# A change to a kernel

A Trainium2 kernel in raw Bass. Each change is traced through the code before it is run; then its result is given, and at the end why.

## The inputs

From the reference program:

~~~python
D_MODEL = 1024
BATCH = 1
SEQ = 1024
DEPTH = 2
GRID_W = 64
CTX_LEN = 256
HEAD_DIM = 64
ROPE_THETA = 10000.0
ROPE_PAIRS_PER_AXIS = HEAD_DIM // 4
QBLOCK = 128
WINDOW = 128
A_HEADS = 8
A_KV_HEADS = 2
B_HEADS = 4
B_V_DIM = 2 * HEAD_DIM
C_HEADS = 8
C_KV_HEADS = 2
N_BRANCHES = 3
A_WIDTH = A_HEADS * HEAD_DIM
B_WIDTH = B_HEADS * B_V_DIM
C_WIDTH = C_HEADS * HEAD_DIM
Q_SIZES = (A_HEADS * HEAD_DIM, B_HEADS * 2 * HEAD_DIM, C_HEADS * HEAD_DIM, N_BRANCHES * D_MODEL)
KV_SIZES = (A_KV_HEADS * HEAD_DIM, A_KV_HEADS * HEAD_DIM, B_HEADS * 2 * HEAD_DIM, B_HEADS * B_V_DIM,
            C_KV_HEADS * HEAD_DIM, C_KV_HEADS * HEAD_DIM)
Q_COLS = sum(Q_SIZES)
IN_COLS = Q_COLS + sum(KV_SIZES)
N_GROUPS = 4
EXPERTS_PER_GROUP = 8
N_EXPERTS = N_GROUPS * EXPERTS_PER_GROUP
TOP_K = 2
EXPERT_HIDDEN = D_MODEL // 2
N_MOD = 6
EPS = 1e-6
NEG_INF = -1e30
kernel_name = "hybrid_diffusion_backbone_ctx_prefix"
~~~

The reference program's inputs, by name, type and shape:

~~~text
x: float32 [1, 1024, 1024]
c: float32 [1, 1024]
ctx: float32 [1, 256, 1024]
c_ctx: float32 [1024]
w_ada: float32 [2, 1024, 6144]
b_ada: float32 [2, 6144]
w_in: float32 [2, 1024, 6144]
a_qnorm: float32 [2, 64]
a_knorm: float32 [2, 64]
b_qnorm: float32 [2, 64]
b_knorm: float32 [2, 64]
c_qnorm: float32 [2, 64]
c_knorm: float32 [2, 64]
lambda_q1: float32 [2, 64]
lambda_k1: float32 [2, 64]
lambda_q2: float32 [2, 64]
lambda_k2: float32 [2, 64]
b_subln: float32 [2, 128]
c_sink: float32 [2, 8]
w_branch_a: float32 [2, 512, 1024]
w_branch_b: float32 [2, 512, 1024]
w_branch_c: float32 [2, 512, 1024]
w_out: float32 [2, 1024, 1024]
w_router_group: float32 [2, 1024, 4]
w_router_expert: float32 [2, 1024, 32]
w_exp_gate: float32 [2, 32, 1024, 512]
w_exp_up: float32 [2, 32, 1024, 512]
w_exp_down: float32 [2, 32, 512, 1024]
~~~

## The kernel

This version passes the check below. Parts that the changes do not touch are left out, as marked.

~~~python
from collections import namedtuple
from contextlib import ExitStack
import math
import numpy as np
import concourse.bass as bass
from concourse import mybir
P = 128
F32 = mybir.dt.float32
F32R = mybir.dt.float32r
BF16 = mybir.dt.bfloat16
I32 = mybir.dt.int32
U32 = mybir.dt.uint32
# ... lines 13 to 16 left out
DEPTH, D, SEQ, CTX = 2, 1024, 1024, 256
T = SEQ + CTX
NT, NL = T // P, SEQ // P
# ... lines 20 to 34 left out
    def __init__(self, sem, slots=0, unit=1):
        self.sem, self.slots, self.unit = sem, slots, unit
    def done(self, g):
        return (g + (1 + self.slots)) * self.unit
# ... lines 39 to 44 left out
def take_waits(eng, taken):
    eng.sem_inc(taken.sem, 1)
class Stage:
    whole_kernel = None
# ... lines 49 to 53 left out
    def sb(self, name, shape, dt=F32, ctx=None):
        return (ctx or self.ctx).enter_context(self.nc.sbuf_tensor(f"{self.name}_{name}", shape, dt))
    def ps(self, name, shape, ctx=None):
        return (ctx or self.ctx).enter_context(self.nc.psum_tensor(f"{self.name}_{name}", shape, F32))
    def sem(self, name):
        s = self.ctx.enter_context(self.nc.semaphore(f"{self.name}_{name}"))
        self.sems.append(s)
        return s
    def event(self, name, slots=0):
        return Event(self.sem(name), slots)
    def dma(self, name, slots=0):
        return Event(self.sem(name), slots, 16)
    def pool_dma(self, name):
        return Event(Stage.whole_kernel.enter_context(self.nc.semaphore(f"{self.name}_{name}")), 0, 16)
# ... lines 68 to 81 left out
def stage_modulation(nc, io, scr):
    COLS, STRIPS = 2 * D, 4
    with Stage(nc, "modulation") as st:
# ... lines 85 to 94 left out
        stored, row_stored = st.dma("mod_stored"), st.dma("silu_stored")
        done, add = st.event("mod_products"), st.event("mod_bias_added")
        with nc.Block() as block:
# ... lines 98 to 103 left out
            def _(act):
# ... lines 105 to 115 left out
                for j in range(STRIPS):
                    act.dma_start(scr["mod"][0, :, j * 512:(j + 1) * 512], row[32 * j:32 * j + 2, :]
                                  ).then_inc(stored.sem, 16)
                act.wait_ge(row_stored.sem, row_stored.done(0))
                act.wait_ge(stored.sem, stored.done(STRIPS - 1))
# ... lines 121 to 136 left out
def mod_rows(scr, l, j, dst, eng):
    return eng.dma_start(dst, scr["mod"][l, :, j * D:(j + 1) * D].partition_broadcast(P))
def stream_rows(io, scr, l, t):
    if l:
        return scr["x2"][ds(t * P, P), :]
# ... lines 142 to 154 stand in the diff
    KP = KD // PIECES
    SWEEPS, VALUES = 6, 5
    w_raw = [ahead.rows[:, b * D:(b + 1) * D].rearrange("p (k n) -> p k n", k=KP) for b in range(RAWS)]
    w_split = [ahead.wide[:, a:a + 2 * D].rearrange("p (c k n) -> p c k n", c=2, k=KP)
               for a in (6 * D, 8 * D, 0, 2 * D, 4 * D)] + [sb("w_split", [P, 2, KP, COLS], F32R)]
    table = sb("rope_table", [P, TABLES, NL + 1, 2, HD])
    rope = sb("rope", [P, NL + 1, 2, HD])
# ... lines 162 to 164 left out
    by_cos = [sb(f"by_cos{b}", [P, COLS]) for b in range(2)]
    turned = [sb(f"turned{b}", [P, COLS]) for b in range(2)]
# ... lines 167 to 172 stand in the diff
    v_staged = [x_square[:, b * COLS:(b + 1) * COLS] for b in range(2)]
    n_stat = sb("norm_stat", [P, 2, 4])
    acc_h = [st.ps(f"hT_acc{b}", [P, D], inner) for b in range(2)]
    const_in, rows_in = st.dma("ident_loaded"), st.dma("mod_rows_loaded")
    x_in = [st.dma(f"x_loaded{b}") for b in range(RING)]
# ... lines 178 to 180 left out
    acc = [st.ps(f"proj_acc{b}", [P, COLS], inner) for b in range(2)]
    turn = [st.ps(f"turn_acc{b}", [P, COLS], inner) for b in range(2)]
    raw_in = [st.dma(f"w_in_loaded{b}") for b in range(RAWS)]
    tab_in, more_in, hT_out = st.dma("rope_loaded"), st.dma("gains_loaded"), st.dma("hT_stored")
    tab, w_hi, w_lo, used = (st.event("rope_tables"), st.event("w_hi"), st.event("w_lo"),
                             st.event("early_piece_used"))
    mm, sq, ss, ms, rt, rs = (st.event("projected"), st.event("head_squares"), st.event("head_sums"),
# ... lines 188 to 193 stand in the diff
    v_out = [st.dma(f"values_stored{b}") for b in range(2)]
    KINDS = ("b_knorm", "a_qnorm", "b_qnorm", "c_qnorm", "a_knorm", "c_knorm")
    PAIR0 = (PAIR_BK, PAIR_AQ, PAIR_BQ, PAIR_CQ, PAIR_AK)
    n_steps = [nq if 1 <= p <= 3 else NT for p in range(SWEEPS)]
# ... lines 198 to 208 left out
    def table_of(slot, t, which, n):
        return table[:, slot, min(t, NL), which, :].unsqueeze(1).to_broadcast([P, n, HD])
    w_in = io["w_heads"][l].rearrange("(k p) n -> p k n", p=P)
    with nc.Block() as block:
        @block.sync
        def _(sp):
            def load_rows(who):
                for j in range(2):
                    sp.dma_start(rows[:, j, :], scr["mod"][l, who, j * D:(j + 1) * D].partition_broadcast(P)
                                 ).then_inc(rows_in.sem, 16)
# ... lines 219 to 225 stand in the diff
                    sp.wait_ge(w_lo.sem, w_lo.done(n - RAWS))
                sp.dma_start(w_raw[n % RAWS][:, :, :], w_in[:, q * KP:(q + 1) * KP, p * COLS:(p + 1) * COLS]
                             ).then_inc(raw_in[n % RAWS].sem, 16)
            def store_hT(part, k):
                sp.dma_start(scr["hT"][part, :, k:k + 2, :], hT[:, part, k:k + 2, :].bitcast(F32)
# ... lines 231 to 247 left out
            def load_first_head():
                for b in range(2):
                    sp.wait_ge(qk_out[b].sem, qk_out[b].done((n_heads + 1 - b) // 2 - 1))
                    sp.wait_ge(v_out[b].sem, v_out[b].done(NT // 2 - 1))
# ... lines 252 to 265 left out
            sp.dma_start(ident[:, :], io["k_ident"]).then_inc(const_in.sem, 16)
# ... lines 267 to 274 left out
            for p in range(SWEEPS):
                for s in range(n_steps[p]):
                    g = first[p] + s
                    if p == 0:
                        if s + RING < NT:
                            load_x(s + RING)
                        if s == NL - 2:
                            sp.wait_ge(nhd.sem, nhd.done(NL - 1))
                            load_rows(1)
                    if p == 1 and s < KD:
                        if s == 0:
                            sp.wait_ge(nlo.sem, nlo.done(NT - 1))
                        store_hT(s // (KD // 2), s % (KD // 2) * 2)
                    if p + 1 < SWEEPS and s in (1, 2, 6, 7):
                        load(p + 1, (1, 2, 6, 7).index(s))
# ... lines 290 to 298 left out
            for b in range(2):
                sp.wait_ge(qk_out[b].sem, qk_out[b].done((n_heads + 1 - b) // 2 - 1))
                sp.wait_ge(v_out[b].sem, v_out[b].done(NT - 1))
        @block.scalar
        def _(act):
            def split(p, q):
                n = p * PIECES + q
                act.wait_ge(raw_in[n % RAWS].sem, raw_in[n % RAWS].done(n // RAWS))
                if n >= SLOTS:
                    if q < 2:
# ... lines 309 to 314 stand in the diff
                n = heads_of(p) // 2
                act.wait_ge(tr.sem, tr.done(g))
                if g >= 2:
# ... lines 318 to 326 stand in the diff
                act.activation(n_stat[:, b, 2:3], n_stat[:, b, 1:2], ACT.Sqrt).then_inc(nrt.sem, 1)
            def norm_hi(t):
# ... lines 329 to 340 stand in the diff
                    if p == 0:
                        if s + 2 < NT:
                            norm(s + 2)
# ... lines 344 to 351 stand in the diff
                    act.wait_ge(mm.sem, mm.done(g))
                    if g < n_heads:
# ... lines 354 to 363 left out
                    if g < n_heads:
                        n = heads_of(p)
                        act.wait_ge(ms.sem, ms.done(g))
# ... lines 367 to 372 stand in the diff
                n = p * PIECES + q
                dve.wait_ge(w_hi.sem, w_hi.done(n))
                dve.tensor_tensor(w_split[n % SLOTS][:, 1, :, :], w_raw[n % RAWS][:, :, :],
                                  w_split[n % SLOTS][:, 0, :, :].bitcast(F32), ALU.subtract).then_inc(w_lo.sem, 1)
            def heads_lo(g):
                (p, _), b = where(g), g % 2
                n = heads_of(p) // 2
# ... lines 380 to 385 stand in the diff
                    dve.wait_ge(rows_in.sem, rows_in.done(2 * (t // NL) + 1))
                    dve.tensor_scalar(rows[:, 1, :], rows[:, 1, :], 1.0, None, ALU.add).then_inc(plus1.sem, 1)
                    dve.wait_ge(plus1.sem, plus1.done(t // NL))
                dve.wait_ge(nsq.sem, nsq.done(t))
                dve.tensor_scalar(n_stat[:, b, 1:2], n_stat[:, b, 0:1], 1.0 / D, EPS, ALU.mult, ALU.add
                                  ).then_inc(nms.sem, 1)
# ... lines 392 to 397 stand in the diff
                dve.tensor_tensor(x[:, :], x[:, :], rows[:, 0, :], ALU.add).then_inc(nhd.sem, 1)
            def norm_lo(t):
                dve.wait_ge(nhi.sem, nhi.done(t))
# ... lines 401 to 412 stand in the diff
                    if p == 0:
                        if s + 2 < NT:
# ... lines 415 to 423 stand in the diff
                    if g < n_heads:
# ... lines 425 to 453 left out
        def _(pool):
            TABLE_PARTS = ((0, 0, 0, HD), (1, 0, HD // 2, HD // 2), (1, HD // 2, 0, HD // 2))
            def make_table(n, part):
# ... lines 457 to 460 left out
                pool.tensor_tensor(table[:, n % TABLES, :, which, d0:d0 + w], rope[:, :, which, d0:d0 + w],
                                   gain[:, n, g0:g0 + w].unsqueeze(1).to_broadcast([P, NL + 1, w]), ALU.mult
                                   ).then_inc(tab.sem, 1)
            def rotate(g):
# ... lines 465 to 469 left out
                take_waits(pool, taken)
                for h0, h1, _, slot in kinds(p):
                    for half_ in range(2):
                        src = heads(normed[b], h0, h1)[:, :, (1 - half_) * 32:(1 - half_) * 32 + 32]
                        o = pool.tensor_tensor(heads(turned[b], h0, h1)[:, :, half_ * 32:half_ * 32 + 32], src,
# ... lines 475 to 478 left out
                pool.wait_ge(cs.sem, cs.done(g))
# ... lines 480 to 494 stand in the diff
                            if TABLE_AT[p, s - part] == 1 and part == 0:
# ... lines 496 to 498 left out
        def _(pe):
            PASSES = ((0, 0), (0, 1), (1, 0))
            def transposes(g):
# ... lines 502 to 505 left out
                for j in range(heads_of(p) // 2):
                    m = pe.transpose(turn[b][:, j * P:(j + 1) * P], turned[b][:, j * P:(j + 1) * P], ident[:, :])
                m.then_inc(tr.sem, 1)
            def norm_transposes(t):
# ... lines 510 to 512 left out
                for k in range(KD):
                    m = pe.transpose(acc_h[t % 2][:, k * P:(k + 1) * P], xh[t % RING][:, k * P:(k + 1) * P], ident[:, :])
# ... lines 515 to 567 left out
def attend_gqa(nc, io, scr, l, nq, st, shared, banded, first=None, before_it=None, ahead=None):
# ... lines 569 to 571 left out
    ident, keys, queries, values, probs, probsT, out, stat, scores, acc, halves, halves_out = (
# ... lines 573 to 614 left out
    def gpsimd(pool):
        if clear_results:
            pool.memset(zeros[:, :], 0.0).then_inc(zeroed.sem, 1)
            pool.wait_ge(zeroed.sem, zeroed.done(0))
            with pool.Fori(NE, MAX_JOBS) as j:
                pool.dma_start(scr["ye"][ds(j * P, P), :], zeros[:, :]).then_inc(cleared.sem, 16)
# ... lines 621 to 657 left out
    def sync(sp, after_first=None):
# ... lines 659 to 766 left out
    def vector(dve):
# ... lines 768 to 821 left out
        if banded:
            dve.wait_ge(band_in.sem, band_in.done(1))
            dve.tensor_copy(ident_r[:, :], ident[:, :]).then_inc(const_split.sem, 1)
# ... lines 825 to 827 left out
        else:
            dve.wait_ge(const_in.sem, const_in.done(0))
            dve.tensor_tensor(halves[:, :], ident[:, 0:HD], ident[:, HD:P], ALU.add).then_inc(halves_ready.sem, 1)
# ... lines 831 to 840 left out
def attend_b(nc, io, scr, l, nq, st, shared, before_it, ahead):
    NH, VD = 4, 2 * HD
    ident = shared.ident
# ... lines 844 to 867 left out
    taken = st.event("pool_waits_taken")
# ... lines 869 to 1068 left out
    def gpsimd(pool):
        def body(n):
            for s in range(nq):
                g, k, a, w = n * nq + s, s % 2, steps[s].n // 2 * P, steps[s].n * P
                pool.wait_ge(cf.sem, cf.done(g * 3 + 2))
                take_waits(pool, taken)
# ... lines 1075 to 1077 left out
                pool.tensor_tensor(p0[k][:, a:w], p0[k][:, a:w], p1[k][:, a:w], ALU.add
                                   ).then_inc(df.sem, 1)
# ... lines 1080 to 1086 stand in the diff
        rows = layer.enter_context(nc.sbuf_tensor(f"ahead{l}_rows", [P, 4 * T], F32))
        out_in = [dma(f"w_out_loaded{b}") for b in range(4)]
        with ExitStack() as both:
# ... lines 1090 to 1103 stand in the diff
        sp.wait_ge(a.y_out[head].sem, a.y_out[head].done(3))
    sp.wait_ge(b.y_out.sem, b.y_out.done(3))
# ... lines 1106 to 1112 left out
def first_values(ahead):
    return ahead.rows[:, 0:NT * HD].rearrange("p (t n) -> p t n", n=HD)
def ahead_hT(ahead):
    return ahead.wide[:, 0:2 * KD * 512].rearrange("p (c k n) -> p c k n", c=2, k=KD)
def ahead_weights(ahead, b):
    return ahead.rows[:, b * MERGE_ROWS:(b + 1) * MERGE_ROWS]
def load_ahead(io, scr, l, b_last, ahead, sp):
    sp.wait_ge(b_last.yd.sem, b_last.yd.done(b_last.last))
    for half in range(2):
        sp.dma_start(ahead_hT(ahead)[:, half, :, :].bitcast(F32), scr["hT"][half, :, :, 0:512]
# ... lines 1123 to 1126 left out
def stage_attend(nc, io, scr, l, nq, ahead, early):
    with Stage(nc, f"attend{l}") as st:
# ... lines 1129 to 1138 left out
        with nc.Block() as block:
            @block.sync
            def _(sp):
                sp.dma_start(shared.ident[:, :], io["k_ident"]).then_inc(shared.const_in.sem, 16)
# ... lines 1143 to 1168 left out
class RestOfModulation:
    RING, PER = 2, 4
    def __init__(self, io, scr, l, st, spare):
        self.io, self.scr, self.l = io, scr, l
# ... lines 1173 to 1183 left out
        self.turned, self.copied, self.stored = st.event("mod_turned"), st.event("mod_copied"), st.dma("mod_stored")
# ... lines 1185 to 1217 left out
        done = n0 * self.whos + b * 2 * self.whos
# ... lines 1219 to 1237 left out
    def copy_rows(self, act, turn):
# ... lines 1239 to 1242 left out
        for l, who, a, b, source, row in self.stores():
            act.dma_start(self.scr["mod"][l, who, a * D:b * D].rearrange("(j p) -> j p", p=P),
                          self.out[row:row + (b - a) * KD, source, :]).then_inc(self.stored.sem, 16)
# ... lines 1246 to 1249 left out
    def wait_stored(self, act):
        act.wait_ge(self.stored.sem, self.stored.done(len(self.stores()) - 1))
def stage_merge(nc, io, scr, l, nq, ahead, early):
    KB = 4
    YK = 3 * KB
    KU = KD + KB
    chunks = [(0, 4), (4, 4)] + ([(8, 2)] if nq > NL else [])
    UC = 3 * KD
    with Stage(nc, f"merge{l}") as st:
        ident = early.ident
        hT = ahead_hT(ahead)
# ... lines 1261 to 1267 left out
        w_split = [st.sb(f"w_split{b}", [P, 2, KU, P], F32R) for b in range(3)]
# ... lines 1269 to 1277 left out
        out_rows, out_in = ahead.rows, ahead.out_in
# ... lines 1279 to 1314 left out
        with nc.Block() as block:
            @block.sync
            def _(sp):
# ... lines 1318 to 1331 left out
                def body(c, f):
# ... lines 1333 to 1339 left out
                    if isinstance(f, int) and f == KD - 1 and c + 1 == len(chunks):
                        sp.wait_ge(wl.sem, wl.done(unit(c, f, 2)))
                        for k in range(4):
                            sp.dma_start(out_rows[:, k * D:(k + 1) * D], io["w_out"][l, k * P:(k + 1) * P, :]
                                         ).then_inc(out_in[k].sem, 16)
# ... lines 1345 to 1359 left out
            def _(act):
                def split(c, f, b):
                    if c < len(chunks):
                        act.wait_ge(w_in[b].sem, w_in[b].done(f + c * KD))
                        if later(unit(c, f, b), 3):
                            act.wait_ge(mb.sem, mb.done(unit(c, f, b) - 3))
                        act.copy(w_split[b][:, 0, :, :], w_raw[b][:, :, :]).then_inc(wh.sem, 1)
# ... lines 1367 to 1421 left out
            def _(dve):
                def split(c, f, b):
                    if c < len(chunks):
                        dve.wait_ge(wh.sem, wh.done(unit(c, f, b)))
                        dve.tensor_tensor(w_split[b][:, 1, :, :], w_raw[b][:, :, :],
                                          w_split[b][:, 0, :, :].bitcast(F32), ALU.subtract).then_inc(wl.sem, 1)
# ... lines 1428 to 1516 left out
            def _(pe):
# ... lines 1518 to 1550 left out
                def first_body(c):
# ... lines 1552 to 1565 left out
                    if rest.ends(c, 0):
                        rest.turn(pe, turn, ident)
                    for b in range(3):
                        branch(c, 0, b)
                def body(c, f):
# ... lines 1571 to 1573 left out
                    if rest.ends(c, f):
                        rest.turn(pe, turn, ident)
# ... lines 1576 to 1582 left out
N_ROUTE = NG + NE
C_PICK4, C_PICK32, C_TILE, C_JOB = 0, 4, 36, 46
# ... lines 1585 to 1591 stand in the diff
        more_jobs = st.sb("more_jobs", [1, 1], I32)
        r = Routing(
            st.sb("small", [P, N_SMALL]), st.sb("token", [P, NT], I32),
# ... lines 1595 to 1601 stand in the diff
            raw_in = [[st.dma(f"raw_{n}{half}_loaded") for half in range(2)] for n in ("gate", "up", "down")]
            with ExitStack() as inner:
                output_and_route(nc, io, scr, l, nq, st, inner, ident, r, scat, raw, raw_in, rows, out_in)
            raw.append(st.sb("raw_down", [P, 2, 2048], F32, weights))
            gate = st.sb("gate_rows", [P, 2, D], F32, weights)
            gate_in, x1_in = st.dma("gate_loaded"), [st.dma(f"x1_loaded{n}") for n in range(3)]
            x1 = [raw[t // 4][:, t // 2 % 2, t % 2 * D:(t % 2 + 1) * D] for t in range(nq)]
# ... lines 1609 to 1614 stand in the diff
    def sb(name, shape, dt=F32):
        return st.sb(name, shape, dt, inner)
    RAW = 4
    w_raw = [rows[:, b * D:(b + 1) * D] for b in range(RAW)]
# ... lines 1619 to 1625 left out
    hT = [sb(f"hT_tile{b}", [P, KD, P]) for b in range(2)]
    square = sb("square", [P, D])
    stat = sb("norm_stat", [P, 2, 4])
    acc = [st.ps(f"out_acc{b}", [P, D], inner) for b in range(2)]
    acc_t = st.ps("hT_acc", [P, D], inner)
    lg = [st.ps(f"logit_acc{b}", [P, 512], inner) for b in range(2)]
    RANK, TOTAL = slice(64, 64 + NE), slice(128, 128 + NE)
    zeros = sb("zeros", [P, NE * T // P], I32)
# ... lines 1634 to 1646 left out
    m_in, x_in = ([st.dma(f"{n}{b}") for b in range(2)] for n in ("mT_loaded", "x_loaded"))
# ... lines 1648 to 1659 left out
    with nc.Block() as block:
        @block.sync
        def _(sp):
            def load(p, b):
# ... lines 1664 to 1671 left out
                sp.dma_start(x[b][:, :], stream_rows(io, scr, l, t)).then_inc(x_in[b].sem, 16)
# ... lines 1673 to 1681 left out
            sp.dma_start(ident[:, :], io["k_ident"]).then_inc(const_in.sem, 16)
# ... lines 1683 to 1697 left out
        def _(pool):
            def scatter(t):
                pool.wait_ge(rb.sem, rb.done(t * NB + NB - 1))
                for c in range(2):
                    pool.indirect_dma_start(
                        out=scr["token_of"], out_offset=bass.IndirectOffsetOnAxis(
                            ap=row_first[:, t, c:c + 1].bitcast(U32), axis=0),
                        in_=r.token[:, t:t + 1], in_offset=None).then_inc(scat.sem, 16)
# ... lines 1706 to 1725 left out
        def _(act):
            def copy(t, b):
# ... lines 1728 to 1730 left out
                act.copy(hT[b][:, :, :], acc_t[:, :].rearrange("p (k n) -> p k n", k=KD)).then_inc(cp.sem, 1)
            def body(p, who):
                for b in range(2):
# ... lines 1734 to 1737 left out
                    act.dma_start(scr["x1"][ds(t * P, P), :], o[b][:, :]).then_inc(x1_out[b].sem, 16)
# ... lines 1739 to 1753 left out
        def _(dve):
# ... lines 1755 to 1813 left out
            def body(p, who):
                for b in range(2):
# ... lines 1816 to 1821 left out
                    dve.wait_ge(x_in[b].sem, x_in[b].done(p))
# ... lines 1823 to 1928 left out
def expert_half(io, l, e, n, half):
    w = io[("w_exp_gate", "w_exp_up", "w_exp_down")[n]]
    rows = w.shape[2] // 2
    return w[l, e, half * rows:(half + 1) * rows, :].rearrange("o (k p) n -> p (o k) n", p=P)
def run_experts(nc, io, scr, l, nq, st, inner, ident, jobs, starts, more_jobs, r, scat, raw, raw_in,
                gate, gate_in, x1, x1_in, rows):
    def sb(name, shape, dt=F32):
        return st.sb(name, shape, dt, inner)
    HK = EH // P
# ... lines 1938 to 1940 left out
    index = sb("index", [P, 1], I32)
# ... lines 1942 to 1944 left out
    hT = sb("hiddenT", [P, 2, HK, P], F32R)
# ... lines 1946 to 1949 left out
    i_in, x_in = st.pool_dma("index_loaded"), st.pool_dma("rows_gathered")
# ... lines 1951 to 1955 left out
    taken, ended = st.event("pool_waits_taken"), st.event("result_waits_taken")
# ... lines 1957 to 1959 left out
    xt, xh, xl, gm, um, dm, sg, hm, ht, hh, hl, yd = (st.event(n) for n in (
# ... lines 1961 to 1984 left out
    def wait_split(eng, n, half, g):
        if n == DOWN and half == 1:
            eng.wait_ge(w_lo_pool.sem, w_lo_pool.done(g))
        elif n == DOWN:
# ... lines 1989 to 1991 left out
    with nc.Block() as block:
        @block.sync
        def _(sp):
            sp.wait_ge(x_in.sem, x_in.done(0))
# ... lines 1996 to 2006 left out
            def body(g, last):
                if not last:
                    load(GATE, g + 1)
                    load(UP, g + 1)
# ... lines 2011 to 2017 stand in the diff
        @block.gpsimd
        def _(pool):
            def gather(g):
                if later(g, 1):
                    pool.wait_ge(x_in.sem, x_in.done(g - 1))
                    if CONTEXT:
                        pool.wait_ge(kind_read.sem, kind_read.done(g - 1))
                if isinstance(g, int):
                    start = g * T
                else:
                    start = pool.value_load(starts[0:1, ds(g, 1)], min_val=0, max_val=NE * T - P)
                pool.dma_start(index[:, :], scr["token_of"][ds(start, P), :]).then_inc(i_in.sem, 16)
                pool.wait_ge(i_in.sem, i_in.done(g))
                if later(g, 1):
                    pool.wait_ge(xt.sem, xt.done(g - 1))
                take_waits(pool, taken)
                pool.indirect_dma_start(
                    out=x, out_offset=None, in_=scr["h2"],
                    in_offset=bass.IndirectOffsetOnAxis(ap=index[:, :].bitcast(U32), axis=0)
                ).then_inc(x_in.sem, 16)
                if CONTEXT:
                    pool.tensor_copy(row_token[:, ds(g, 1)], index[:, :]).then_inc(kind_read.sem, 1)
            def rest_of_down(g):
                pool.wait_ge(w_hi[DOWN].sem, w_hi[DOWN].done(g * 2 + 1))
                take_waits(pool, taken)
# ... lines 2043 to 2056 left out
        def _(act):
            def split(n, g):
                if later(g, 1):
                    act.wait_ge(products[n].sem, products[n].done(g - 1))
                for half in range(2):
                    act.wait_ge(raw_in[n][half].sem, raw_in[n][half].done(g))
                    act.copy(w[n][:, 0, half, :], raw[n][:, half, :]).then_inc(w_hi[n].sem, 1)
            def rows_hi(g):
# ... lines 2065 to 2067 left out
                act.copy(xT[:, 0, :, :], acc_x[:, :].rearrange("p (k n) -> p k n", n=P)).then_inc(xh.sem, 1)
            def store_result(g):
                act.wait_ge(yd.sem, yd.done(g))
                act.dma_start(scr["ye"][ds(g * P, P), :], y).then_inc(y_out.sem, 16)
            def body(g, last):
# ... lines 2073 to 2083 left out
                act.copy(hT[:, 0, :, :], acc_h[:, :].rearrange("p (k n) -> p k n", n=P)).then_inc(hh.sem, 1)
# ... lines 2085 to 2093 left out
            take_waits(act, ended)
        @block.vector
        def _(dve):
# ... lines 2097 to 2149 left out
            def split(n, g):
                for half in range(1 if n == DOWN else 2):
                    dve.wait_ge(w_hi[n].sem, w_hi[n].done(g * 2 + half))
                    dve.tensor_tensor(w[n][:, 1, half, :], raw[n][:, half, :], w[n][:, 0, half, :].bitcast(F32),
                                      ALU.subtract).then_inc(w_lo[n].sem, 1)
            def rows_lo(g):
                dve.wait_ge(xh.sem, xh.done(g))
                dve.tensor_tensor(xT[:, 1, :, :], acc_x[:, :].rearrange("p (k n) -> p k n", n=P),
                                  xT[:, 0, :, :].bitcast(F32), ALU.subtract).then_inc(xl.sem, 1)
            def result(g):
# ... lines 2160 to 2163 left out
                if CONTEXT:
                    dve.wait_ge(kind_read.sem, kind_read.done(g))
                    take_waits(dve, gate_taken)
# ... lines 2167 to 2174 left out
            def body(g, last):
# ... lines 2176 to 2186 left out
                dve.tensor_tensor(hT[:, 1, :, :], acc_h[:, :].rearrange("p (k n) -> p k n", n=P),
                                  hT[:, 0, :, :].bitcast(F32), ALU.subtract).then_inc(hl.sem, 1)
# ... lines 2189 to 2205 left out
        def _(pe):
            def transpose_rows(g):
                pe.wait_ge(x_in.sem, x_in.done(g))
# ... lines 2209 to 2258 left out
def combine(nc, io, scr, l, nq, st, inner, row_of, weight, x1, x1_in, out):
    y = [[st.sb(f"y{c}_{t}", [P, D], F32, inner) for t in range(nq)] for c in range(2)]
    y_in = [[st.pool_dma(f"y{c}_gathered{t}") for t in range(nq)] for c in range(2)]
    stored = st.dma("x2_stored")
    m1, m4 = (st.event(n) for n in ("first_added", "x2_ready"))
    with nc.Block() as block:
        @block.gpsimd
        def _(pool):
            for t in range(nq):
                for c in range(2):
                    pool.indirect_dma_start(
                        out=y[c][t][:, :], out_offset=None, in_=scr["ye"],
                        in_offset=bass.IndirectOffsetOnAxis(ap=row_of[:, t, c:c + 1].bitcast(U32), axis=0)
                    ).then_inc(y_in[c][t].sem, 16)
        @block.vector
        def _(dve):
            for t in range(nq):
# ... lines 2276 to 2278 left out
                dve.scalar_tensor_tensor(out=y[0][t][:, :], in0=y[0][t][:, :], scalar=weight[:, 0, t:t + 1],
                                         in1=x1[t], op0=ALU.mult, op1=ALU.add).then_inc(m1.sem, 1)
                dve.wait_ge(y_in[1][t].sem, y_in[1][t].done(0))
                dve.wait_ge(m1.sem, m1.done(t))
                dve.scalar_tensor_tensor(out=y[0][t][:, :], in0=y[1][t][:, :], scalar=weight[:, 1, t:t + 1],
                                         in1=y[0][t][:, :], op0=ALU.mult, op1=ALU.add).then_inc(m4.sem, 1)
        @block.sync
# ... lines 2286 to 2293 stand in the diff
    row = np.repeat(np.arange(rows, dtype=np.float32), GRID_W)
    col = np.tile(np.arange(GRID_W, dtype=np.float32), rows)
    freqs = np.float32(THETA) ** (-np.arange(HD // 4, dtype=np.float32) / np.float32(HD // 4))
    ang = np.concatenate([row[:, None] * freqs, col[:, None] * freqs], axis=-1).astype(np.float32)
    cos, sin = np.cos(ang), np.sin(ang)
    rope = np.zeros((NL + 1, P, 2, HD), np.float32)
    rope[:NL, :, 0] = np.concatenate([cos, cos], -1).reshape(NL, P, HD)
    rope[:NL, :, 1] = np.concatenate([-sin, sin], -1).reshape(NL, P, HD)
    rope[NL, :, 0] = 1.0
# ... lines 2303 to 2306 left out
    small = np.concatenate([np.arange(NG, 0, -1), np.arange(NE, 0, -1), P * np.arange(NT), np.arange(MAX_JOBS),
                            T * np.arange(NE)])
    return {"k_small": np.tile(small.astype(np.float32), (P, 1)),
            "k_token": (np.arange(NT)[None, :] * P + i[:, None]).astype(np.int32),
            "k_rope": rope, "k_band": band, "k_ident": np.eye(P, dtype=np.float32),
            "k_earlier": (i[:, None] < i[None, :]).astype(np.float32)}
def laid_out(inputs):
# ... lines 2314 to 2324 left out
    return {"w_ada_rows0": np.concatenate([w_ada[0][two:], w_ada[1][:two]]), "w_ada_rows1": w_ada[1][two:],
            "b_ada_columns0": np.concatenate([b_ada[0][two:], b_ada[1][:two]]).T, "b_ada_columns1": b_ada[1][two:].T,
            "c_rows": np.concatenate([np.asarray(inputs["c"]).reshape(1, D), np.asarray(inputs["c_ctx"]).reshape(1, D)]),
            "w_router": np.ascontiguousarray(router.reshape(DEPTH, KD, P, NG + NE).transpose(0, 2, 1, 3)),
            "c_cols": np.ascontiguousarray(np.stack(cols, axis=-1)),
            "w_heads": np.concatenate(order, axis=-1),
            "w_merge": np.ascontiguousarray(np.concatenate([gates, branches], axis=4))}
def build(nc, io, out, upto=99):
    scr = {n: nc.dram_tensor(n, list(s), dt).ap() for n, s, dt in (
        ("mod", (DEPTH, 2, N_MOD * D), F32), ("silu", (2, D), F32),
        ("hT", (2, P, KD, T), F32),
# ... lines 2336 to 2339 left out
        ("x1", (T, D), F32), ("x2", (T, D), F32),
        ("h2", (T, D), F32),
        ("token_of", (NE * T, 1), I32),
        ("ye", (MAX_JOBS * P, D), F32),
    )}
# ... lines 2345 to 2352 stand in the diff
        "lambda_q1", "lambda_k1", "lambda_q2", "lambda_k2", "b_subln", "c_sink", "w_out",
        "w_exp_gate", "w_exp_up", "w_exp_down"]
# ... lines 2355 to 2361 left out
    arrays, io = {}, {}
# ... lines 2363 to 2365 left out
        io[name] = nc.dram_tensor(f"in_{name}_dram", a.shape, mybir.dt.from_np(a.dtype), kind="ExternalInput").ap()
# ... lines 2367 to 2370 left out
~~~

## The check

Each version is built for the chip and then run in the instruction-level simulator with its race detector on. The run must end, and the outputs must be finite and agree with the reference within bounds. A version can fail by a data race, a semaphore race, a deadlock, NaN or inf, wrong values, a read of memory that it has not written, or a refusal by the build. The simulator fills memory that was never written with NaN and refuses most reads of bytes that still belong to an earlier tile. The race detector takes semaphore waits and drains, with what follows from them, as order. Queue order serves between TensorE's matmuls and transposes, except in the row-tile case below; on another engine it does not order a compute instruction's write after an earlier compute instruction's read, whatever the distance. It also counts as data races, when nothing orders them, two engines on one PSUM bank and 32-partition quadrant, reads included; two matmuls from different row tiles of one tiling mode into one bank and quadrant; and two Pool instructions in which different Q7 cores both read or both write the same 16 partitions, the cores being counted from each operand's start partition. A wait on an engine's compute instruction covers its earlier compute instructions. Most reads of SBUF or PSUM bytes last written under another tensor's name are refused, padding included.

## Change 1, to the kernel above

~~~diff
--- before.py
+++ after.py
@@ -142,13 +142,13 @@
     if isinstance(t, int) and t >= NL:
         return io["ctx"][0, ds((t - NL) * P, P), :]
     return io["x"][0, ds(t * P, P), :]
-def stage_project(nc, io, scr, l, nq, ahead):
+def stage_project(nc, io, scr, l, nq, ahead, carried):
     with Stage(nc, f"project{l}") as st:
         ident = st.sb("ident", [P, P])
         hT = st.sb("hT", [P, 2, KD, T], F32R)
         with ExitStack() as inner:
-            project_heads(nc, io, scr, l, nq, st, inner, ident, hT, ahead)
-def project_heads(nc, io, scr, l, nq, st, inner, ident, hT, ahead):
+            project_heads(nc, io, scr, l, nq, st, inner, ident, hT, ahead, carried)
+def project_heads(nc, io, scr, l, nq, st, inner, ident, hT, ahead, carried):
     def sb(name, shape, dt=F32):
         return st.sb(name, shape, dt, inner)
     COLS, PIECES, SLOTS, RAWS, TABLES = 512, 4, 6, 3, 3
@@ -167,6 +167,8 @@
     staged = [sb(f"staged{b}", [P, 4, 2, P], F32R) for b in range(2)]
     stat = sb("head_stat", [P, 2, 4, 8])
     RING = 3
+    SUM = l > 0
+    result = [[w_split[4 + b][:, c, :, :].rearrange("p k n -> p (k n)").bitcast(F32) for b in range(2)] for c in range(2)]
     rows = sb("mod_rows", [P, 2, D])
     xh = [ahead.rows[:, 3 * D:4 * D]] + [sb(f"x_tile{b}", [P, D]) for b in range(1, RING)]
     x_square = ahead.rows[:, 4 * D:5 * D]
@@ -188,6 +190,9 @@
                               st.event("head_mean_squares"), st.event("head_roots"), st.event("head_rstd"))
     y, cs, sn, tn = st.event("head_normed"), st.event("times_cos"), st.event("times_sin"), st.event("rotated")
     taken = st.event("pool_waits_taken")
+    added, x_ready, x2_out = st.event("first_result_added"), st.event("x2_ready"), st.dma("x2_stored")
+    result_in = [[st.pool_dma(f"result{c}_gathered{b}") for b in range(2)] for c in range(2)] if SUM else None
+    split_at = (7, 8) if SUM else (3, 5)
     tr, hh, hl, v_ev = (st.event("head_transposed"), st.event("head_hi"), st.event("head_lo"),
                         st.event("values_staged"))
     qk_out = [st.dma(f"heads_stored{b}") for b in range(2)]
@@ -219,7 +224,8 @@
             def load_x(t):
                 if t >= RING:
                     sp.wait_ge(ntr.sem, ntr.done(t - RING))
-                sp.dma_start(xh[t % RING][:, :], stream_rows(io, scr, l, t)).then_inc(x_in[t % RING].sem, 16)
+                src = scr["x1"][t * P:(t + 1) * P, :] if SUM else stream_rows(io, scr, l, t)
+                sp.dma_start(xh[t % RING][:, :], src).then_inc(x_in[t % RING].sem, 16)
             def load(p, q):
                 n = p * PIECES + q
                 if n >= RAWS:
@@ -309,6 +315,8 @@
                         act.wait_ge(mm.sem, mm.done(first[p - 1] - 1))
                     else:
                         act.wait_ge(used.sem, used.done((p - 1) * 2 + q - 2))
+                elif n >= 4 and SUM:
+                    act.wait_ge(x_ready.sem, x_ready.done(NT - 1))
                 act.copy(w_split[n % SLOTS][:, 0, :, :], w_raw[n % RAWS][:, :, :]).then_inc(w_hi.sem, 1)
             def heads_hi(g):
                 (p, _), b = where(g), g % 2
@@ -318,9 +326,15 @@
                     act.wait_ge(qk_out[b].sem, qk_out[b].done(g // 2 - 1))
                 act.copy(staged[b][:, 0:n, 0, :], turn[b][:, 0:n * P].rearrange("p (j n) -> p j n", n=P)
                          ).then_inc(hh.sem, 1)
+            def store_x2(t):
+                act.wait_ge(x_ready.sem, x_ready.done(t))
+                act.dma_start(scr["x2"][t * P:(t + 1) * P, :], xh[t % RING][:, :]).then_inc(x2_out.sem, 16)
             def norm(t):
                 b = t % 2
-                act.wait_ge(x_in[t % RING].sem, x_in[t % RING].done(t // RING))
+                if SUM:
+                    act.wait_ge(x_ready.sem, x_ready.done(t))
+                else:
+                    act.wait_ge(x_in[t % RING].sem, x_in[t % RING].done(t // RING))
                 act.activation(x_square[:, :], xh[t % RING][:, :], ACT.Square,
                                accum_out=n_stat[:, b, 0:1]).then_inc(nsq.sem, 1)
                 act.wait_ge(nms.sem, nms.done(t))
@@ -329,12 +343,18 @@
                 act.wait_ge(ntr.sem, ntr.done(t))
                 act.copy(hT[:, 0, :, t * P:(t + 1) * P], acc_h[t % 2][:, :].rearrange("p (k n) -> p k n", k=KD)
                          ).then_inc(nhi.sem, 1)
+            if SUM:
+                store_x2(0)
             norm(0)
+            if SUM:
+                store_x2(1)
             norm(1)
             split(0, 0)
             norm_hi(0)
             for q in range(1, PIECES):
                 split(0, q)
+            if SUM:
+                store_x2(2)
             for p in range(SWEEPS):
                 for s in range(n_steps[p]):
                     g, b = first[p] + s, s % 2
@@ -344,8 +364,8 @@
                         if s + 1 < NT:
                             norm_hi(s + 1)
                     if p + 1 < SWEEPS:
-                        if s in (3, 5):
-                            split(p + 1, s // 4)
+                        if s in (split_at if p == 0 else (3, 5)):
+                            split(p + 1, (split_at if p == 0 else (3, 5)).index(s))
                         if s == n_steps[p] - 1:
                             split(p + 1, 2)
                             split(p + 1, 3)
@@ -367,6 +387,8 @@
                         act.activation(stat[:, g % 2, 2, 0:n], stat[:, g % 2, 1, 0:n], ACT.Sqrt).then_inc(rt.sem, 1)
                     if 0 <= g - 2 < n_heads:
                         heads_hi(g - 2)
+                    if SUM and p == 0 and s + 3 < NL:
+                        store_x2(s + 3)
         @block.vector
         def _(dve):
             def split(p, q):
@@ -380,6 +402,16 @@
                 dve.wait_ge(hh.sem, hh.done(g))
                 dve.tensor_tensor(staged[b][:, 0:n, 1, :], turn[b][:, 0:n * P].rearrange("p (j n) -> p j n", n=P),
                                   staged[b][:, 0:n, 0, :].bitcast(F32), ALU.subtract).then_inc(hl.sem, 1)
+            def add_results(t):
+                x, b = xh[t % RING], t % 2
+                dve.wait_ge(x_in[t % RING].sem, x_in[t % RING].done(t // RING))
+                dve.wait_ge(result_in[0][b].sem, result_in[0][b].done(t // 2))
+                dve.scalar_tensor_tensor(out=x[:, :], in0=result[0][b], scalar=carried.weight[:, 0, t:t + 1],
+                                         in1=x[:, :], op0=ALU.mult, op1=ALU.add).then_inc(added.sem, 1)
+                dve.wait_ge(result_in[1][b].sem, result_in[1][b].done(t // 2))
+                dve.wait_ge(added.sem, added.done(t))
+                dve.scalar_tensor_tensor(out=x[:, :], in0=result[1][b], scalar=carried.weight[:, 1, t:t + 1],
+                                         in1=x[:, :], op0=ALU.mult, op1=ALU.add).then_inc(x_ready.sem, 1)
             def norm(t):
                 b, x = t % 2, xh[t % RING]
                 if t == 0 or t == NL:
@@ -392,6 +424,8 @@
                 dve.wait_ge(nrt.sem, nrt.done(t))
                 dve.reciprocal(n_stat[:, b, 3:4], n_stat[:, b, 2:3]).then_inc(nrs.sem, 1)
                 dve.wait_ge(nrs.sem, nrs.done(t))
+                if SUM and t < NL:
+                    dve.wait_ge(x2_out.sem, x2_out.done(t))
                 dve.scalar_tensor_tensor(out=x[:, :], in0=x[:, :], scalar=n_stat[:, b, 3:4],
                                          in1=rows[:, 1, :], op0=ALU.mult, op1=ALU.mult).then_inc(nsc.sem, 1)
                 dve.wait_ge(nsc.sem, nsc.done(t))
@@ -401,12 +435,17 @@
                 to = hT[:, :, :, t * P:(t + 1) * P]
                 dve.tensor_tensor(to[:, 1], acc_h[t % 2][:, :].rearrange("p (k n) -> p k n", k=KD),
                                   to[:, 0].bitcast(F32), ALU.subtract).then_inc(nlo.sem, 1)
+            if SUM:
+                add_results(0)
+                add_results(1)
             norm(0)
             norm(1)
             split(0, 0)
             norm_lo(0)
             for q in range(1, PIECES):
                 split(0, q)
+            if SUM:
+                add_results(2)
             for p in range(SWEEPS):
                 for s in range(n_steps[p]):
                     g, b, t = first[p] + s, (first[p] + s) % 2, s
@@ -415,9 +454,11 @@
                             norm(s + 2)
                         if s + 1 < NT:
                             norm_lo(s + 1)
+                        if SUM and s + 3 < NT:
+                            add_results(s + 3)
                     if p + 1 < SWEEPS:
-                        if s in (3, 5):
-                            split(p + 1, s // 4)
+                        if s in (split_at if p == 0 else (3, 5)):
+                            split(p + 1, (split_at if p == 0 else (3, 5)).index(s))
                         if s == n_steps[p] - 1:
                             split(p + 1, 2)
                             split(p + 1, 3)
@@ -480,15 +521,32 @@
                 take_waits(pool, taken)
                 pool.tensor_tensor(turned[b][:, 0:w], turned[b][:, 0:w], by_cos[b][:, 0:w], ALU.add
                                    ).then_inc(tn.sem, 1)
+            def gather(t):
+                if t >= 2:
+                    pool.wait_ge(x_ready.sem, x_ready.done(t - 2))
+                take_waits(pool, taken)
+                for c in range(2):
+                    pool.indirect_dma_start(
+                        out=result[c][t % 2], out_offset=None, in_=scr["ye"],
+                        in_offset=bass.IndirectOffsetOnAxis(ap=carried.row_of[:, t, c:c + 1].bitcast(U32), axis=0)
+                    ).then_inc(result_in[c][t % 2].sem, 16)
             TABLE_AT = {(0, 3): 1, (0, 5): 2, (1, 2): 3, (2, 2): 4, (3, 2): 5}
+            if SUM:
+                gather(0)
+                gather(1)
             pool.wait_ge(tab_in.sem, tab_in.done(1))
             for part in range(3):
                 make_table(0, part)
+            if SUM:
+                gather(2)
+                gather(3)
             pool.wait_ge(tab.sem, tab.done(3 - 1))
             for p in range(VALUES):
                 for s in range(n_steps[p]):
                     if p and s == 0:
                         pool.wait_ge(tab.sem, tab.done(3 * (p + 1 if p < 4 else 6) - 1))
+                    if SUM and p == 0 and s + 4 < NT:
+                        gather(s + 4)
                     rotate(first[p] + s)
                     for part in range(3):
                         if (p, s - part) in TABLE_AT:
@@ -1080,7 +1138,7 @@
         heads(pool, body)
     return Attention(sync_first, sync, sync_last, tensor, scalar, vector, gpsimd, qk, pv, yd, NH * nq - 1, y_out)
 Ahead = namedtuple("Ahead", "wide rows h_in w_in out_in k_in q_in v_in")
-def stage_layer(nc, io, scr, l, nq, out):
+def stage_layer(nc, io, scr, l, nq, out, carried):
     with ExitStack() as layer:
         def dma(name):
             return Event(Stage.whole_kernel.enter_context(nc.semaphore(f"ahead{l}_{name}")), 0, 16)
@@ -1090,14 +1148,15 @@
             ahead = Ahead(both.enter_context(nc.sbuf_tensor(f"ahead{l}_wide", [P, 8 * T], F32R)), rows,
                           [dma(f"hT_{n}_loaded") for n in ("hi", "lo")], [dma(f"w_loaded{b}") for b in range(3)],
                           out_in, *[dma(f"first_{n}_loaded") for n in ("keys", "queries", "values")])
-            stage_project(nc, io, scr, l, nq, ahead)
+            stage_project(nc, io, scr, l, nq, ahead, carried)
             early = Early(both.enter_context(nc.sbuf_tensor(f"early{l}_ident", [P, P], F32)),
                           both.enter_context(nc.sbuf_tensor(f"early{l}_y", [P, 4, Y_COLS], F32)),
                           both.enter_context(nc.sbuf_tensor(f"early{l}_subln_gain", [P, 2 * HD], F32)),
                           dma("early_loaded"))
             stage_attend(nc, io, scr, l, nq, ahead, early)
             stage_merge(nc, io, scr, l, nq, ahead, early)
-        stage_experts(nc, io, scr, l, nq, out, rows, out_in)
+        stage_experts(nc, io, scr, l, nq, out, rows, out_in, carried)
+Carried = namedtuple("Carried", "row_of weight")
 Early = namedtuple("Early", "ident y gain loaded")
 def load_early(scr, io, l, early, a, b, sp):
     for head in range(2):
@@ -1585,7 +1644,7 @@
 C_FIRST = C_JOB + MAX_JOBS
 N_SMALL = C_FIRST + NE
 Routing = namedtuple("Routing", "small token earlier ones hot rank row rel g_rel g_soft rel_exp total row_of weight")
-def stage_experts(nc, io, scr, l, nq, out, rows, out_in):
+def stage_experts(nc, io, scr, l, nq, out, rows, out_in, carried):
     with Stage(nc, f"experts{l}") as st:
         ident = st.sb("ident", [P, P])
         jobs, starts = (st.sb(n, [1, MAX_JOBS], I32) for n in ("jobs", "starts"))
@@ -1595,7 +1654,7 @@
             st.sb("earlier_bf16", [P, P], BF16), st.sb("ones_bf16", [P, P], BF16), st.sb("hot", [P, nq, 2, NE]),
             st.sb("rank", [P, nq, 2]), st.sb("row", [P, nq, 2]), st.sb("rel", [P, nq]), st.sb("g_rel", [P, nq, NG]),
             st.sb("g_soft", [P, nq, NG]), st.sb("rel_exp", [P, nq]), st.sb("total", [P, NE]),
-            st.sb("row_of", [P, nq, 2], I32), st.sb("weight", [P, 2, nq]))
+            carried.row_of[:, 0:nq, :], carried.weight[:, :, 0:nq])
         scat = st.pool_dma("token_of_filled")
         with ExitStack() as weights:
             raw = [st.sb(f"raw_{n}", [P, 2, 2048], F32, weights) for n in ("gate", "up")]
@@ -1609,6 +1668,8 @@
             with ExitStack() as inner:
                 run_experts(nc, io, scr, l, nq, st, inner, ident, jobs, starts, more_jobs, r, scat, raw, raw_in,
                             gate, gate_in, x1, x1_in, rows)
+            if l < DEPTH - 1:
+                return
             with ExitStack() as inner:
                 combine(nc, io, scr, l, nq, st, inner, r.row_of, r.weight, x1, x1_in, out)
 def output_and_route(nc, io, scr, l, nq, st, inner, ident, r, scat, raw, raw_in, rows, w_in):
@@ -2011,7 +2072,7 @@
                 if later(g, 1):
                     load(DOWN, g)
             each_job(sp, n_jobs, body)
-            for t in range(nq):
+            for t in range(nq if l == DEPTH - 1 else 0):
                 if t % 2 == 0:
                     wait_split(sp, t // 4, t // 2 % 2, n_jobs - 1)
                 sp.dma_start(x1[t], scr["x1"][t * P:(t + 1) * P, :]).then_inc(x1_in[t // 4].sem, 16)
@@ -2286,8 +2347,7 @@
         def _(sp):
             for t in range(nq):
                 sp.wait_ge(m4.sem, m4.done(t))
-                dst = out[0, t * P:(t + 1) * P, :] if l == DEPTH - 1 else scr["x2"][t * P:(t + 1) * P, :]
-                sp.dma_start(dst, y[0][t][:, :]).then_inc(stored.sem, 16)
+                sp.dma_start(out[0, t * P:(t + 1) * P, :], y[0][t][:, :]).then_inc(stored.sem, 16)
             sp.wait_ge(stored.sem, stored.done(nq - 1))
 def host_constants():
     rows = SEQ // GRID_W
@@ -2345,8 +2405,10 @@
     plan = [lambda: stage_modulation(nc, io, scr)]
     for l in range(DEPTH):
         nq = NT if l < DEPTH - 1 else NL
-        plan.append(lambda l=l, nq=nq: stage_layer(nc, io, scr, l, nq, out))
+        plan.append(lambda l=l, nq=nq: stage_layer(nc, io, scr, l, nq, out, carried))
     with ExitStack() as Stage.whole_kernel:
+        carried = Carried(Stage.whole_kernel.enter_context(nc.sbuf_tensor("carried_row_of", [P, NT, 2], I32)),
+                          Stage.whole_kernel.enter_context(nc.sbuf_tensor("carried_weight", [P, 2, NT], F32)))
         for stage in plan[:upto]:
             stage()
 _INS = ["x", "ctx", "w_ada", "b_ada", "a_qnorm", "a_knorm", "b_qnorm", "b_knorm", "c_qnorm", "c_knorm",
~~~

### Trace

1. The diff, in order.
- `stage_project`/`project_heads` gain `carried`.
- `SUM = l > 0`. `result[c][b]` is a view of `w_split[4 + b][:, c]`.
- New events `added`, `x_ready`, `x2_out`; four `result_in` semaphores; `split_at`.
- `load_x` reads `x1` in layer 1.
- ACT `split` waits on `x_ready(9)` for n = 4, 5. New `store_x2`; ACT `norm` waits on `x_ready`; the splits move to s = 7, 8.
- DVE gains `add_results` and a wait on `x2_out` before the scaling.
- Pool gains `gather`.
- `row_of` and `weight` move to whole-kernel tensors. Layer 0 returns before `combine`, the x1 reload is limited to the last layer, and `combine` stores only to `out`.

2. Shapes of `result`. KP = 8 // 4 = 2 and COLS = 512, so one half of a slot is 2 × 512 = 1024 = D fp32 per partition, one `ye` row. Slot 4 is `ahead.wide[:, 4D:6D]`; slot 5 is the separate `w_split`. `xh[0]` and the raw pieces are in `ahead.rows`, so nothing overlaps. The gather writes and `add_results` reads through the same tensor names.

3. Do weights overwrite results too early? Sweep 0 uses slots 0 to 3. n = 4 and 5 take slots 4 and 5, and ACT first does `act.wait_ge(x_ready.sem, x_ready.done(NT - 1))`. DVE writes the low half only after `w_hi.done(n)`, which follows that wait. n = 6 returns to slot 0. `gather(t)` reuses buffer t % 2 after `x_ready.done(t - 2)`. Both hazards are closed by these waits.

4. Gather semaphores: `result_in[c][t % 2]` has one DMA in flight each, since t waits on `x_ready(t - 2)`, which itself followed `result_in` for t − 2. `done(t // 2)` is 16, 32, up to 80 at t = 8, 9. The counts agree.

5. Deadlock at the start? Pool issues gathers 0 and 1; SP's initial x loads are in left-out lines but the ring of three is unchanged. DVE adds 0 and 1, ACT stores 0 and runs `norm(0)`. Pool gathers 2 and 3 need `x_ready(0)`, `x_ready(1)`, both before any DVE norm. `add_results(2)` follows the DVE splits, and ACT's `store_x2(2)` follows ACT's splits, so neither holds the other.

6. Deadlock in the middle, s = 1? DVE `norm(3)` needs `x2_out(3)`; ACT issued `store_x2(3)` at the end of s = 0, after `x_ready(3)` from DVE at s = 0. `add_results(4)` needs `gather(4)`, issued by Pool at s = 0 before `rotate`, after `x_ready(2)`. No cycle appears.

7. Deadlock at s = 6, 7? SP at s = 6 issues `load_x(9)` after `ntr(6)`, then waits `nhd(7)`, produced by DVE at s = 5, and loads the context rows. DVE at s = 6 does `norm(8)`, `norm_lo(7)`, `add_results(9)`. ACT at s = 7 then passes `x_ready(9)` and splits n = 4. SP's load of n = 7 at s = 7 waits `w_lo(4)`, coming from that split. Stores run t = 0, 1, 2, then s + 3 up to 7: eight, matching the `t < NL` waits. Closed.

8. Ring reuse: `store_x2(t)` reads `xh[t % 3]`. DVE overwrites it only after `x2_out.done(t)`, and `load_x(t + 3)` follows `ntr(t)`, hence that wait, provided the wait really means store t.

9. Does it? `x2_out` is one semaphore with `done(t)` = 16(t + 1). For t = 0 the wait is ≥ 16. What else may raise it by then? ACT runs `store_x2(0)`, `norm(0)`, `store_x2(1)`. ACT's `norm(0)` waits only on `x_ready(0)` and `nms(0)`. DVE raised `x_ready(1)` in `add_results(1)`, before its `norm(0)` began, and raised `nms(0)` before its `x2_out` wait. So `store_x2(1)` can be issued while store 0 is still in flight and before DVE has passed `dve.wait_ge(x2_out.sem, x2_out.done(0))`. No line makes ACT wait for store 0 to finish.

10. Could the ACT queue order the two completions? The Trainium skill's DMA page says that completion is not FIFO per issuing engine, that two DMAs in flight sharing one semaphore can fill each other's count, and that each in-flight slot needs its own. So the 16 can be met by increments of store 1, while store 0 still reads `xh[0]` and DVE overwrites it. Other streams here follow that: `x_in`, `raw_in`, `qk_out`, `v_out` and `result_in` are lists by buffer.

11. Is the overlap confined to the first pair? Store 2 follows `x_ready(2)`, which DVE raises after `norm(1)` and so after `x2_out.done(1)`. Store s + 3 follows `x_ready(s + 3)`, raised after `norm(s + 2)` and its wait. Only stores 0 and 1 overlap, because `add_results(1)` precedes `norm(0)`. One such wait is enough.

12. Remaining places. `scalar_tensor_tensor` takes SBUF fp32 tensors and a [P, 1] fp32 scalar, legal on DVE; the in-place second step waits on `added`. `carried.row_of` is written under that name through `r.row_of` for t = 0 to 9 in layer 0, and layer 1 rewrites it only in its experts stage. `x1` has ten tiles from layer 0. `x2` is read by a later stage after DVE's wait for all eight stores. The removal of `combine` in layer 0 leaves its `ye` read to the next stage; ACT's final `y_out` wait is in left-out lines. Space grows by 160 bytes of data per partition at most.

13. Weighing. Slots, counts, shapes and progress hold. The fault met is the wait for ≥ 16 on `x2_out` with stores 0 and 1 both able to supply increments: a semaphore race, with the overwrite of `xh[0]` following from it. The forecast is a semaphore race in layer 1's projection. What remains in doubt is whether the detector takes two DMAs of one ACT queue as ordered, in which case the version would pass.

Verdict before the run: it fails with a semaphore race (chance of passing: 22 in 100).

### Result

The version failed with a semaphore race.

~~~text
SemaphoreRace: DVE (I-17541) waits for semaphore $111 project1_x2_stored >= 16, which can be met by Activation (I-16978) (incremented it to 16) and also by Activation (I-16984) (incremented it to 32): on hardware the wait may pass after either.
~~~

## Trying a fix

Step 9 found it: the waiter is DVE's `x2_out.done(0)`, semaphore $111 at 16; the rival increments, reaching 16 and 32, are ACT's `store_x2(0)` and `store_x2(1)`. The repair must give these overlapping stores separate semaphores, keeping both in flight.

~~~diff
--- before.py
+++ after.py
@@ -191,5 +191,6 @@
     y, cs, sn, tn = st.event("head_normed"), st.event("times_cos"), st.event("times_sin"), st.event("rotated")
     taken = st.event("pool_waits_taken")
-    added, x_ready, x2_out = st.event("first_result_added"), st.event("x2_ready"), st.dma("x2_stored")
+    added, x_ready = st.event("first_result_added"), st.event("x2_ready")
+    x2_out = [st.dma(f"x2_stored{b}") for b in range(2)]
     result_in = [[st.pool_dma(f"result{c}_gathered{b}") for b in range(2)] for c in range(2)] if SUM else None
     split_at = (7, 8) if SUM else (3, 5)
@@ -329,5 +330,5 @@
             def store_x2(t):
                 act.wait_ge(x_ready.sem, x_ready.done(t))
-                act.dma_start(scr["x2"][t * P:(t + 1) * P, :], xh[t % RING][:, :]).then_inc(x2_out.sem, 16)
+                act.dma_start(scr["x2"][t * P:(t + 1) * P, :], xh[t % RING][:, :]).then_inc(x2_out[t % 2].sem, 16)
             def norm(t):
                 b = t % 2
@@ -426,5 +427,5 @@
                 dve.wait_ge(nrs.sem, nrs.done(t))
                 if SUM and t < NL:
-                    dve.wait_ge(x2_out.sem, x2_out.done(t))
+                    dve.wait_ge(x2_out[t % 2].sem, x2_out[t % 2].done(t // 2))
                 dve.scalar_tensor_tensor(out=x[:, :], in0=x[:, :], scalar=n_stat[:, b, 3:4],
                                          in1=rows[:, 1, :], op0=ALU.mult, op1=ALU.mult).then_inc(nsc.sem, 1)
~~~

Stores 0 and 1 now count separately. Store t + 2 on the same semaphore follows `x_ready(t + 2)`, which DVE raises after its wait for store t, so it cannot fill that count. Four stores per parity give 16 to 64, matching `done(t // 2)`. One semaphore more per projection stage is a small cost. The main doubt is a hidden second fault in the gathers, the aliased weight slots or the carried tensors. Chance of passing: 80 in 100.

The patched version passed the check.

The pass bears out the cause and the `done(t // 2)` counts in the simulator; the patched version was not run on a chip. The patch cures the fault: it gives stores 0 and 1 separate counts, adds no wait, and gives up neither their overlap nor any part of the change, at the price of one more semaphore per projection stage. Its three hunks form one mend, and the printed lines show no other place that needs it. The try's word "must" is too strong: by the printed order, a DVE wait for both stores, at 32, before it scales `xh[0]` would also keep both in flight, though that was not run.

## Why change 1 failed

The rule that decides: a wait for at least a count of DMA increments is safe only if every increment that it does not count is ordered after the wait, or after the increments that it counts. Store 1's increments are ordered after neither. The Trainium skill's DMA page gives the reason: completion is not first in, first out per issuing engine, so a later DMA can fill an earlier one's count. Before the change `combine` made the `x2` stores, from a separate tile each, and waited once for all of them, so their order of completion did not matter.

On a chip (not run) DVE could scale `xh[0]` while store 0 still reads it, corrupting `x2`; that page reports stale data on trn2 from such sharing.

The trace in hindsight. Steps 9 and 10 decided it, and step 11 holds on recount: only the first pair of stores overlaps. The result settles step 13's doubt about "two DMAs of one ACT queue": for this wait the detector does not take their increments as ordered. The patched version, which keeps the rest and passes, supports the slot, ring and progress findings of steps 3 to 8. Step 5 rested on left-out x loads, and step 12 left the `y_out` wait to left-out lines.

To carry over. When a change adds a stream of DMA stores counted on one semaphore, check at every trip, the first ones included, whether a later store's increments are ordered after the wait for the earlier store or after the increments which that wait counts. If they are ordered after neither, even on one issuing queue, give each in-flight slot its own semaphore, wait for the full count of all the stores in flight, or order the later store.
